# A change to a kernel

A Trainium2 kernel in raw Bass. Each change is traced through the code before it is run; then its result is given, and at the end why.

## The inputs

From the reference program:

~~~python
D_MODEL = 1024
BATCH = 1
SEQ = 256
DEPTH = 2
N_HEADS = 8
N_KV_HEADS = 2
HEAD_DIM = 64
GQA_GROUP = N_HEADS // N_KV_HEADS
ATTN_WIDTH = N_HEADS * HEAD_DIM
KV_WIDTH = N_KV_HEADS * HEAD_DIM
WINDOW = 128
BLOCK = 128
ROPE_THETA = 500000.0
ROT_DIM = HEAD_DIM // 4
POOL_SIZES = (2, 4, 8, 16)
POOL_WIDTH = D_MODEL // 2
POOL_GROUP = POOL_WIDTH // len(POOL_SIZES)
N_BRANCHES = 2
IN_WIDTH = ATTN_WIDTH + 2 * KV_WIDTH + POOL_WIDTH + N_BRANCHES * D_MODEL
D_FF = 2816
EPS = 1e-6
SSD_D_INNER = D_MODEL
SSD_HEADDIM = 64
SSD_HEADS = SSD_D_INNER // SSD_HEADDIM
SSD_GROUPS = 2
SSD_HPG = SSD_HEADS // SSD_GROUPS
SSD_STATE = 128
SSD_CONV = 4
SSD_CHUNK = 128
SSD_CONV_DIM = SSD_D_INNER + 2 * SSD_GROUPS * SSD_STATE
RET_HEADS = 4
RET_QK_DIM = 128
RET_HEAD_V = D_MODEL // RET_HEADS
RET_CHUNK = 128
ROPE_BASE = 10000.0
ATT_Q_HEADS = 16
ATT_KV_HEADS = 2
ATT_GROUP = ATT_Q_HEADS // ATT_KV_HEADS
ATT_HEAD_DIM = D_MODEL // ATT_Q_HEADS
ATT_BLOCK = 128
REL_BUCKETS = 32
def setup_inputs(seed=0):
    out = dict(first_inputs(seed))
    for name, value in second_inputs(seed + 1).items():
        if name != "x":
            out[name + "_2"] = value
    return out
def setup_inputs(seed=0):
    import zlib
    import numpy as np
    out = dict(_drawn_inputs(seed))
    spreads = {}
    factors = {'b_gate': 5.766, 'attn_sink': 8.0, 'attn_sinks_2': 6.973}
    for name, (base, spread) in spreads.items():
        noise = np.random.default_rng([zlib.crc32(name.encode()), seed]).standard_normal(out[name].shape)
        drawn = base * np.exp(spread * noise) if base else spread * noise
        out[name] = __import__('jax').numpy.asarray(drawn.astype(out[name].dtype))
    for name, factor in factors.items():
        out[name] = (out[name] * factor).astype(out[name].dtype)
    return out
~~~

## The kernel

This version passes the check below. Parts that the changes do not touch are left out, as marked.

~~~python
from contextlib import ExitStack
import numpy as np
import concourse.bass as bass
from concourse import mybir
ALU = mybir.AluOpType
ACT = mybir.ActivationFunctionType
AX = mybir.AxisListType
F32 = mybir.dt.float32
F32R = mybir.dt.float32r
ds = bass.ds
P = 128
EPS = 1e-6
SLOTS = 4
# ... lines 14 to 29 left out
    def use(self, name, i=0):
        return self.at[name, i]
MIXER_UNITS = (21, 56)
WORK = (
    [("pool", 2), ("mixp", 2), ("qkT", 3), ("scores00", 4), ("scores01", 4), ("probsT00", 4), ("probsT01", 4),
# ... lines 35 to 41 stand in the diff
    [("turn_r", 4), ("turn_s", 4), ("turn_y", 4)],
)
CHUNKS = (
    [("q", (0,)), ("kv", (1,)), ("p", (0,)), ("gate", (1, 0, 1)), ("pv0", (0,)), ("gate_b", (1,)), ("br_p", (1, 1)),
     ("br_a", (0, 1))],
# ... lines 47 to 51 left out
def tables(depth):
    def every(of):
        return [[((b, l, name), n) for name, n in of[b]] for b in range(2) for l in range(depth)]
    norms = []
    for b in range(2):
        for l in range(depth):
# ... lines 58 to 63 left out
        if not b:
            norms.append(((b, depth - 1, "final"), 2))
    chunks = Table(2, every(CHUNKS))
    last = {}
    for b in range(2):
        for l in range(depth):
# ... lines 70 to 72 left out
        last=last,
        work=Table(4, every(WORK)),
# ... lines 75 to 80 left out
def build(nc, a):
    depth, dm, d_ff = a["ffn1_w1"].shape
# ... lines 83 to 89 left out
    first_unit, n = {}, 0
    for b, l, name in stages:
        first_unit[b, l, name] = n
# ... lines 93 to 101 left out
    with ExitStack() as ctx:
        def sb(name, shape, dt=F32):
            return ctx.enter_context(nc.sbuf_tensor(name, shape, dt))
        def sem(name):
            return ctx.enter_context(nc.semaphore(name))
# ... lines 107 to 114 left out
        after = nc.alloc_sbuf_tensor_at("after", [P, 16, 2, P], F32, offset=nc.sbuf_base - 2 * kd * 2 * P * 4)
        ident = sb("ident", [P, P])
        field = sb("field", [P, 14400])
# ... lines 118 to 120 left out
        causal = sb("causal", [P, 3 * P])
# ... lines 122 to 150 left out
        wide_work = ctx.enter_context(nc.psum_tensor("work", [P, 4, 512], F32))
        work = [wide_work[:, i, :] for i in range(4)]
        acc = [ctx.enter_context(nc.psum_tensor(f"acc{i}", [P, 512], F32)) for i in range(4)]
        def view(at, *shape):
# ... lines 155 to 157 left out
            return field[:, at:at + n].rearrange(f"p ({' '.join(names)}) -> p {' '.join(names)}",
                                                 **dict(zip(names, shape)))
        A = dict(
# ... lines 161 to 180 left out
        S = dict(rows=view(2048, 2, 1536), padded=view(5120, 12, 2 * P + 3), z=view(2048, 2, dm), cb=view(4096, 2, 3 * P),
                 conv=lambda t: view(11776 + 256 * t if t < 10 else 9216 + 256 * (t - 10), 2 * P),
                 skip=view(7168, 2, dm), xdt=view(5120, 2, dm), gate=view(9728, 2, dm), seg=view(11776, 6, 2 * P), scaled=view(13312, dm),
                 y=view(7168, 2, dm))
        heads16 = lambda at: sm[:, at:at + 32].rearrange("p (r h) -> p r h", r=2)
# ... lines 186 to 191 stand in the diff
        ret_var, ret_rstd = sm[:, 448:456], sm[:, 456:464]
        top = sm[:, 0:16].rearrange("p (r h) -> p r h", r=2)
        minus_top = sm[:, 16:32].rearrange("p (r h) -> p r h", r=2)
        total = sm[:, 32:48].rearrange("p (r h) -> p r h", r=2)
        sink_e = sm[:, 48:64].rearrange("p (r h) -> p r h", r=2)
# ... lines 197 to 200 left out
        unit_used = [sem(f"unit_used{s}") for s in range(SLOTS)]
        work_filled = [sem(f"work_filled{i}") for i in range(4)]
        work_read = [sem(f"work_read{i}") for i in range(4)]
# ... lines 204 to 214 left out
        blk_loaded = sem("blk_loaded")
# ... lines 216 to 233 left out
        ret_rstd_ready = sem("ret_rstd_ready")
        ret_ready = sem("ret_ready")
        dt_abs_ready = sem("dt_abs_ready")
        dt_exp_ready = sem("dt_exp_ready")
        da_ready = sem("da_ready")
# ... lines 239 to 245 stand in the diff
        y_done = sem("y_done")
        y_ready = sem("y_ready")
        h_ready = sem("h_ready")
        h_added = sem("h_added")
        half_summed = sem("half_summed")
# ... lines 251 to 270 left out
        hidden_turned = sem("hidden_turned")
        hidden_hi = sem("hidden_hi")
        hidden_split = sem("hidden_split")
        post_scaled = sem("post_scaled")
        exponent_set = sem("exponent_set")
# ... lines 276 to 283 stand in the diff
            return short.get(pos, UNIT)
        def raw_count(pos):
            return pos % RAWS, pos // RAWS + 1
        def used_count(pos, r=1):
            slot, n = unit_count(pos)
            return slot, n * 2 + (r + 1)
# ... lines 290 to 297 left out
        def half_count(stage, r):
            block, l, name = stages[stage]
            if name == "m":
                slot, n = used_count(first_unit[stages[stage + 1]] - 2, r)
                return unit_used[slot], n
            return half_summed, 2 * (2 * (depth * block + l) + (name == "f2")) + r + 1
# ... lines 304 to 311 left out
        def ffn_count(block, l, name, per):
            return per * (2 * (depth * block + l) + (name == "f2"))
# ... lines 314 to 316 left out
        def ffn_index(block, l, name):
            return 2 * (depth * block + l) + (name == "f2")
# ... lines 319 to 331 left out
        def _(sp):
            def load(pos, parts):
                at, _ = raw_count(pos)
                if pos >= RAWS:
                    slot, n = used_count(pos - RAWS)
                    sp.wait_ge(unit_used[slot], n)
# ... lines 338 to 355 left out
            def small(block, l, name):
# ... lines 357 to 359 left out
                if name == "f2":
                    sp.dma_start(vec[:, 0:8], a["gain1"][l + (depth * block + 1)]).then_inc(gain1_loaded, 16)
# ... lines 362 to 370 left out
            def mixer_small(block, l):
                if not block:
                    for dst, src in ((band, "band"), (window, "window")):
                        sp.dma_start(dst, a[src]).then_inc(blk_loaded, 16)
                    sp.dma_start(pool_w, a["pool_w"][l].rearrange("g c d -> c g d")) \
                        .then_inc(blk_loaded, 16)
# ... lines 377 to 466 left out
            def constants(j):
                if j:
                    return
                sp.dma_start(field[0:32, 4096:4112], a["rel_bias_2"]).then_inc(consts_loaded, 16)
                sp.dma_start(field[0:32, 4200:4584], a["one_hot"]).then_inc(consts_loaded, 16)
                sp.dma_start(field[0:16, 4600:4984], a["unseen"]).then_inc(consts_loaded, 16)
                sp.dma_start(causal[:, :], a["causal"]).then_inc(consts_loaded, 16)
# ... lines 474 to 476 left out
            def second_block(j):
                if j == 1:
                    for dst, src in ((decay, a["decay"]), (rope2, a["rope2"])):
                        sp.dma_start(dst, src).then_inc(blk_loaded, 16)
                    sp.wait_ge(scratch_stored, 16 * PIECES)
                if 2 <= j < 6:
                    g = j - 2
                    sp.dma_start(rel_bias[:, 4 * g:4 * g + 4, :],
                                 bass.AP(a["scratch"].tensor, P - 1 + 4 * g * 3 * P * P,
                                         [[3 * P - 1, P], [3 * P * P, 4], [1, 2 * P]])) \
                        .then_inc(blk_loaded, 16)
# ... lines 488 to 499 left out
        def _(pool):
# ... lines 501 to 521 left out
            for block in range(2):
                for l in range(depth):
                    for name in ("f1", "m", "f2"):
# ... lines 525 to 528 left out
                                inverse(0, l, 0, r)
                        if block and name == "m":
                            inverse(1, l, 0, 0)
                            pool.wait_ge(ret_var_ready, l + 1)
                            nc.gpsimd.tensor_tensor(ret_rstd, ret_var, minus_half[:, :], ALU.pow) \
# ... lines 534 to 546 stand in the diff
                                .then_inc(rs_ready, 1)
                        if block:
                            for r in range(2):
                                mean_scale(block, l, "post_" + name, r)
                if not block:
                    for r in range(2):
                        mean_scale(0, depth - 1, "final", r)
        @block_.tensor
        def _(pe):
            for s in range(SLOTS):
                pe.sem_inc(unit_used[s], 2)
# ... lines 558 to 569 left out
            def turn(block, l, name, src, pairs, wait):
                for i in pairs:
                    bank, n = count("work", block, l, name, i)
                    wait(i)
                    pe.wait_ge(work_read[bank], n)
                    transposes(bank, src, 2 * i * P).then_inc(work_filled[bank], 1)
            def turned(block, l, name, i):
                bank, n = count("work", block, l, name, i)
                pe.wait_ge(work_read[bank], n + 1)
# ... lines 579 to 591 left out
            def first_chunk(stage, pos, out, early=lambda: None):
                turn_at = 4 if not stage else 7 if stages[stage] == (1, 0, "f1") else 6
                for r in range(2):
                    for q in range(2):
# ... lines 596 to 609 left out
                        last.then_inc(unit_used[slot], 1)
            def ffn(block, name, l):
# ... lines 612 to 615 left out
                def gate_up_turned(pos, step, q):
                    slot, n = unit_count(pos + q)
                    pe.wait_ge(unit_split[slot], n + 1)
                    for s in range(2):
# ... lines 620 to 635 left out
                        last.then_inc(unit_used[slot], 1)
                def gate_up_rows(pos, q, r):
# ... lines 638 to 645 left out
                    last.then_inc(unit_used[slot], 1)
# ... lines 647 to 673 left out
                def down(pos, step, r, k0=0, first=False, end=False):
# ... lines 675 to 680 left out
                    down_part(pos, r, 1, k0, first, end).then_inc(unit_used[slot], 1)
# ... lines 682 to 720 left out
                down_part(u + 3 * steps - 1, 1, 1, 2, end=True).then_inc(unit_used[slot], 1)
                if at == 2:
                    turn_h(stage + 1, 0)
            def part(block, l, name, i, q, pos, r, x, kts=4, cols=512, units=2, turn_name=None):
# ... lines 725 to 735 left out
                last.then_inc(unit_used[slot], 1)
# ... lines 737 to 740 left out
            def project_out(block, l, pos):
                def rows(c, q, r, turn_name=None):
# ... lines 743 to 753 left out
                    last.then_inc(unit_used[slot], 1)
# ... lines 755 to 764 left out
            def fill(block, l, name, i=0):
                bank, n = count("work", block, l, name, i)
                pe.wait_ge(work_read[bank], n)
                return work[bank], work_filled[bank]
# ... lines 769 to 782 left out
            def probs_turned(block, l, g, r, e):
                nk = key_tiles(block, r)
                for hp in range(4):
                    bank, filled = fill(block, l, f"probsT{g}{r}", hp)
# ... lines 787 to 791 left out
                    last.then_inc(filled, 1)
# ... lines 793 to 808 left out
            def turn_mixed(block, l, c):
                turn(block, l, "turn_y", mixed2 if block else A["gate"][0], (2 * c, 2 * c + 1), lambda i: pe.wait_ge(
                    mixed_ready, events(block, l, (4, 4), 2 * c + 2)))
            def mixer1(l):
# ... lines 813 to 826 left out
                pe.wait_ge(blk_loaded, events(0, l, (48, 48), 48))
                pair, n = chunk_count(0, l, "p")
                pe.wait_ge(chunk_read[pair], n)
                for i in range(2):
                    bank, filled = fill(0, l, "pool", i)
# ... lines 832 to 837 left out
                    last.then_inc(filled, 1)
                rows("gate", 0, 1, 0)
                for i in range(2):
                    bank, filled = fill(0, l, "mixp", i)
# ... lines 842 to 845 left out
                    last.then_inc(filled, 1)
                rows("gate", 0, 1, 1)
                pe.wait_ge(rows_ready, events(0, l, ROWS, 1))
                for i in range(3):
                    bank, n = count("work", 0, l, "qkT", i)
                    pe.wait_ge(work_read[bank], n)
                    src, c = (A["qk"], 2 * i * P) if i < 2 else (A["kk"].rearrange("p r g n -> p r (g n)"), 0)
                    transposes(bank, src, c).then_inc(work_filled[bank], 1)
# ... lines 854 to 878 left out
            def mixer2(l):
# ... lines 880 to 883 left out
                def transposed(name, src, tiles, k0=0):
                    for i in range(tiles // 2):
                        bank, n = count("work", 1, l, name, k0 + i)
                        pe.wait_ge(work_read[bank], n)
                        transposes(bank, src, 2 * i * P).then_inc(work_filled[bank], 1)
# ... lines 889 to 903 left out
                for i in range(4):
                    bank, filled = fill(1, l, "decay", i)
# ... lines 906 to 908 left out
                    nc.tensor.matmul(bank[:, 2 * P:3 * P], R["qT"][:, 4 + i, P:2 * P], R["qT"][:, i, P:2 * P],
                                     start=True, stop=True).then_inc(filled, 1)
# ... lines 911 to 932 left out
                for i in range(4):
                    r, hp = divmod(i, 2)
                    bank, filled = fill(1, l, "ret", i)
                    for s in range(2):
                        hd = 2 * hp + s
                        turned(1, l, "decay", hd)
                        v = slice(hd * 256, hd * 256 + 256)
                        last = nc.tensor.matmul(bank[:, s * 256:(s + 1) * 256], R["w"][:, hd, r * P:(r + 1) * P],
                                                R["v"][:, 0, v], start=True, stop=not r)
                        if r:
                            last = nc.tensor.matmul(bank[:, s * 256:(s + 1) * 256], R["w"][:, hd, 2 * P:3 * P],
                                                    R["v"][:, 1, v], start=False, stop=True)
                    last.then_inc(filled, 1)
# ... lines 946 to 969 left out
                both("gate_a1", 0, 1, 28)
                chunk("xbc", 0, 30)
                chunk("xbc", 1, 32)
                chunk("xbc", 2, 34)
# ... lines 974 to 980 stand in the diff
                        bank, n = count("work", 1, l, "xbcT", i)
                        pe.wait_ge(work_read[bank], n)
                        transposes(bank, S["rows"], 2 * i * P).then_inc(work_filled[bank], 1)
                pe.wait_ge(out_split, l + 1)
# ... lines 985 to 994 left out
                def turn_xs(c):
                    pe.wait_ge(xc_ready, 3 * l + c + 1)
                    for r in range(2):
                        bank, filled = fill(1, l, "xsT", 2 * c + r)
                        for t in range(4):
                            last = nc.tensor.transpose(bank[:, t * P:(t + 1) * P],
                                                       S["conv"](4 * c + t)[:, r * P:(r + 1) * P], ident[:, :])
                        last.then_inc(filled, 1)
# ... lines 1003 to 1006 left out
                pe.wait_ge(xc_ready, 3 * l + 3)
                for g in range(2):
                    b, c = S["conv"](8 + g), S["conv"](10 + g)
                    bank, filled = fill(1, l, "cb", g)
# ... lines 1011 to 1023 stand in the diff
                        bank, filled = fill(1, l, "mid", g)
                        nc.tensor.matmul(bank[:, :], S["cb"][:, g, 2 * P:3 * P], S["scaled"][:, g * 512:(g + 1) * 512],
                                         start=True, stop=True).then_inc(filled, 1)
                def weigh(hd):
                    pair, n = count("chunks", 1, l, "ys", hd // 8)
                    if hd % 8 == 0:
                        pe.wait_ge(chunk_read[pair], n * 2)
                    pe.wait_ge(seg_ready, l * 16 + (hd + 1))
                    c, v = (hd % 8) * 64, slice(hd * 64, hd * 64 + 64)
                    w = S["seg"][:, hd % 6, :]
# ... lines 1034 to 1058 stand in the diff
                chunk("br_s", 0, 48, yt, "turn_s")
                both("br_s", 1, 0, 50, yt)
                turn_mixed(1, l, 0)
                both("br_s", 1, 1, 50, yt)
                project_out(1, l, m + 52)
            for block in range(2):
                for l in range(0, depth):
# ... lines 1066 to 1069 left out
        def _(act):
            def split(pos):
# ... lines 1072 to 1076 left out
                act.wait_ge(unit_used[slot], n * 2)
# ... lines 1078 to 1086 left out
            def turn_hi(block, l, name, pairs, dst, k0, scale):
                for i in pairs:
                    bank, n = count("work", block, l, name, i)
                    act.wait_ge(work_filled[bank], n)
# ... lines 1091 to 1103 left out
            def square_out(stage, pos, r):
                slot, n = used_count(pos, r)
                summed, m = half_count(stage, r)
                for c in range(2):
                    if c:
                        act.wait_ge(unit_used[slot], n)
# ... lines 1110 to 1131 left out
            def silu(u, j, r):
                slot, n = used_count(u + 3 * j if j else u + 1, r)
                act.wait_ge(unit_used[slot], n)
                nc.scalar.activation(act_gate[:, r, :], work[2 + r][:, 0:NARROW], ACT.Silu,
                                     scale=rs[:, r:r + 1]).then_inc(silu_ready, 1)
            def enter(stage, end=None):
# ... lines 1138 to 1145 left out
                if name == "f1":
                    act.wait_ge(gain1_loaded, l * 16 + (16 + 16 * depth * block))
                if name == "m":
                    act.wait_ge(vec_loaded, 32 * (depth * block + l) + 32)
# ... lines 1150 to 1183 left out
            def ffn(block, name, l):
# ... lines 1185 to 1199 left out
                def copy_part(dst, step, s, copied):
                    slot, n = used_count(u + 3 * step, s)
                    act.wait_ge(unit_used[slot], n)
# ... lines 1203 to 1248 left out
            def take(block, l, name, i, pos, parts, func=ACT.Copy):
                pair, _ = count("chunks", block, l, name, i)
                for r in range(2):
                    slot, n = used_count(pos, r)
                    act.wait_ge(unit_used[slot], n)
# ... lines 1254 to 1256 left out
            def copy_bank(block, l, name, i, dst):
                bank, n = count("work", block, l, name, i)
                act.wait_ge(work_filled[bank], n)
                nc.scalar.copy(dst, work[bank][:, :].rearrange("p (t n) -> p t n", t=2)).then_inc(work_read[bank], 1)
# ... lines 1261 to 1288 left out
            def copy_probs(block, l, g, r, e):
                n = 2 * P * key_tiles(block, r)
                for hp in range(4):
                    bank, m = count("work", block, l, f"probsT{g}{r}", hp)
                    act.wait_ge(work_filled[bank], m)
                    nc.scalar.copy(e(g, r, hp).rearrange("p s n -> p (s n)"), work[bank][:, 0:n]).then_inc(work_read[bank], 1)
# ... lines 1295 to 1339 left out
            def mixer2(l):
# ... lines 1341 to 1377 left out
                nc.scalar.activation(a_exp, row[:, 16:32], ACT.Exp).then_inc(dt_exp_ready, 1)
# ... lines 1379 to 1408 left out
                slot, n = used_count(m + 25)
                act.wait_ge(unit_used[slot], n)
# ... lines 1411 to 1420 left out
                rows("xbc", 0, 31, S["rows"])
                through(37)
                rows("xbc", 1, 33, S["rows"])
                through(39)
                rows("xbc", 2, 35, S["rows"])
                through(40)
                def take_xbc(i):
                    bank, n = count("work", 1, l, "xbcT", i)
                    act.wait_ge(work_filled[bank], n)
                    for t in range(2):
                        w = vec[:, 88 + 2 * i + t:89 + 2 * i + t]
                        nc.scalar.activation(S["conv"](2 * i + t), work[bank][:, t * 256:(t + 1) * 256], ACT.Copy, scale=w)
                    nc.scalar.copy(S["padded"][:, 2 * i:2 * i + 2, 3:2 * P + 3],
                                   work[bank][:, :].rearrange("p (t n) -> p t n", t=2)).then_inc(work_read[bank], 1)
                act.wait_ge(padded_ready, l + 1)
# ... lines 1436 to 1444 stand in the diff
                        last = nc.scalar.activation(S["conv"](t), S["conv"](t), ACT.Silu, bias=vec[:, 40 + t:41 + t])
                    last.then_inc(xc_ready, 1)
                conv_silu(0)
                through(44)
                rows("z", 0, 41, S["z"], ACT.Silu)
                through(45)
                conv_silu(1)
                through(46)
                conv_silu(2)
# ... lines 1454 to 1465 stand in the diff
                decays(range(0, 3))
                through(47)
                decays(range(3, 6))
                decays(range(6, 9))
# ... lines 1470 to 1473 left out
                gate(1, l, "gate_s", 0, S["gate"][:, :, 0:512], 8)
# ... lines 1475 to 1477 left out
                turn_hi(1, l, "turn_s", range(4), yt_hi, 0, [gain("s") + t for t in range(kd)])
                squares(S["y"], 6, field[:, 2048:3072].bitcast(mybir.dt.bfloat16))
                through(51)
                gate(1, l, "gate_s", 1, S["gate"][:, :, 512:1024], 10)
                through(54)
                turn_hi(1, l, "turn_y", range(2), yt_hi, 0, 0.5)
                through(55)
                turn_hi(1, l, "turn_y", range(2, 4), yt_hi, 0, 0.5)
                through(57)
                enter(number[1, l, "f2"], "post")
            for block in range(2):
                for l in range(0, depth):
# ... lines 1490 to 1493 left out
        def _(dve):
# ... lines 1495 to 1497 left out
            for i in range(4):
                dve.sem_inc(work_read[i], 1)
            for i in range(2):
                dve.sem_inc(chunk_read[i], 2)
            def split(pos):
# ... lines 1503 to 1508 left out
                nc.vector.tensor_tensor(w_lo[:, at, 0:n], raw[:, at, 0:n], w_hi[:, slot, 0:n].bitcast(F32),
                                        ALU.subtract).then_inc(unit_split[slot], 1)
            def split_half(pos, i):
                c = slice(i * UNIT // 2, (i + 1) * UNIT // 2)
                dve.wait_ge(hi_split[pos] if i else first_hi, 1 if i else pos + 1)
                nc.vector.tensor_tensor(w_lo[:, pos, c], raw[:, pos, c], w_hi[:, pos, c].bitcast(F32),
                                        ALU.subtract).then_inc(unit_split[pos] if i else first_split, 1)
            def turn_lo(block, l, name, pairs, hi, lo, k0, scale):
                for i in pairs:
# ... lines 1518 to 1525 left out
                    last.then_inc(work_read[bank], 1)
# ... lines 1527 to 1537 left out
            def summed(stage, pos, r, c):
                slot, n = used_count(pos, r)
                half_sem, m = half_count(stage, r)
                if c:
                    dve.wait_ge(unit_used[slot], n)
# ... lines 1543 to 1570 left out
            def norm_final(r):
                n = norm_count(0, depth - 1, "final", r)
                dve.wait_ge(squared, squared_count(0, depth - 1, "final", r))
# ... lines 1574 to 1584 left out
            def enter(stage, end=None, by=0.5):
                block, l, name = stages[stage]
                u = first_unit[block, l, name]
                if name == "f1":
                    dve.wait_ge(gain1_loaded, l * 16 + (16 + 16 * depth * block))
                if name == "m":
                    dve.wait_ge(vec_loaded, 32 * (depth * block + l) + 32)
# ... lines 1592 to 1625 left out
            def ffn(block, name, l):
# ... lines 1627 to 1630 left out
                def hidden_halves():
                    dve.wait_ge(hidden_hi, steps_before + 1)
                    nc.vector.tensor_tensor(yt_lo[:, 2:4, :], acc[3][:, :].rearrange("p (t n) -> p t n", t=2),
                                            yt_hi[:, 2:4, :].bitcast(F32), ALU.subtract).then_inc(hidden_split, 1)
# ... lines 1635 to 1646 left out
                def hidden_low(step):
                    dve.wait_ge(hidden_hi, steps_before + (step + 1))
                    k = hidden_slot(step)
                    nc.vector.tensor_tensor(yt_lo[:, k:k + 2, :], hid_t, yt_hi[:, k:k + 2, :].bitcast(F32),
                                            ALU.subtract).then_inc(hidden_split, 1)
                def hidden_row(r):
                    dve.wait_ge(hidden_hi, steps_before + (steps + r))
                    k = slice(r * P, (r + 1) * P)
                    nc.vector.tensor_tensor(yt_lo[:, 2:4, k], work[r][:, 0:2 * P].rearrange("p (t n) -> p t n", t=2),
                                            yt_hi[:, 2:4, k].bitcast(F32), ALU.subtract).then_inc(hidden_split, 1)
# ... lines 1657 to 1697 left out
            def add_bias(block, l, name, i, pos, g, slot_, c, rows=range(2)):
                pair, _ = count("chunks", block, l, name, i)
                for r in rows:
                    slot, n = used_count(pos, r)
                    dve.wait_ge(unit_used[slot], n)
# ... lines 1703 to 1710 left out
            def mask_scores(block, l, g, r, e, by_head, sink):
                cols = P * key_tiles(block, r)
                for hp in range(4):
                    bank, n = count("work", block, l, f"scores{g}{r}", hp)
                    dve.wait_ge(work_filled[bank], n)
                    piece = e(g, r, hp)[:, :, 0:cols]
                    nc.vector.scalar_tensor_tensor(
                        piece, work[bank][:, :].rearrange("p (s n) -> p s n", s=2)[:, :, 0:cols], 64 ** -0.5,
                        by_head(r, slice(4 * (hp // 2) + hp % 2, 4 * (hp // 2) + hp % 2 + 3, 2)), ALU.mult, ALU.add).then_inc(work_read[bank], 1)
                    dve.wait_ge(work_read[bank], n + 1)
# ... lines 1721 to 1726 left out
                nc.vector.tensor_tensor(sink_e[:, r, :], sink, top[:, r, :], ALU.subtract).then_inc(tops_ready, 1)
# ... lines 1728 to 1735 left out
            def gated(block, l, name, c, pos, g, k, rows=range(2)):
                pair, _ = count("chunks", block, l, name, c)
                dve.wait_ge(gate_ready, events(block, l, GATES, k))
                for r in rows:
                    slot, n = used_count(pos, r)
                    dve.wait_ge(unit_used[slot], n)
# ... lines 1742 to 1744 left out
            def mixer1(l):
# ... lines 1746 to 1759 left out
                heads = [A["qk"][:, r, :].rearrange("p (h d) -> p h d", d=64) for r in range(2)]
# ... lines 1761 to 1778 left out
                dve.wait_ge(blk_loaded, events(0, l, (48, 48), 48))
# ... lines 1780 to 1806 left out
            def mixer2(l):
# ... lines 1808 to 1817 left out
                tt, stt, ts = nc.vector.tensor_tensor, nc.vector.scalar_tensor_tensor, nc.vector.tensor_scalar
                through(6)
                dve.wait_ge(blk_loaded, 48 * depth + 96)
# ... lines 1821 to 1843 left out
                stt(dt_abs, dt_x, -1.0, dt_x, ALU.mult, ALU.max).then_inc(dt_abs_ready, 1)
                through(11)
                bank, n = count("work", 1, l, "rqkT", 3)
                dve.wait_ge(work_filled[bank], n)
                place_k(B["kk"], lambda r: B["k"][:, r, :]).then_inc(rows_ready, 1)
                through(12)
                for i in range(4):
                    bank, n = count("work", 1, l, "decay", i)
                    dve.wait_ge(work_filled[bank], n)
                    tt(R["w"][:, i, 0:2 * P], work[bank][:, 0:2 * P], decay[:, i, :], ALU.mult)
                    tt(R["w"][:, i, 2 * P:3 * P], work[bank][:, 2 * P:3 * P], decay[:, i, 0:P], ALU.mult) \
                        .then_inc(work_read[bank], 1)
# ... lines 1856 to 1861 left out
                for i in range(4):
                    bank, n = count("work", 1, l, "ret", i)
                    dve.wait_ge(work_filled[bank], n)
# ... lines 1865 to 1870 left out
                ts(ret_var, mv[:, :, 1], EPS, None, ALU.add).then_inc(ret_var_ready, 1)
                for i in range(4):
                    r, hp = divmod(i, 2)
                    bank, n = count("work", 1, l, "ret", i)
                    for s in range(2):
                        hd = 2 * hp + s
                        last = ts(R["v"][:, r, hd * 256:(hd + 1) * 256], work[bank][:, s * 256:(s + 1) * 256],
                                  mv[:, 2 * i + s, 0:1], None, ALU.subtract)
                    last.then_inc(work_read[bank], 1)
# ... lines 1880 to 1884 left out
                for i in range(4):
                    bank, n = count("work", 1, l, "ret", i)
                    dve.wait_ge(work_read[bank], n + 1)
# ... lines 1888 to 1915 left out
                tt(yt_lo[:, 0:4, :], B["oT"], yt_hi[:, 0:4, :].bitcast(F32), ALU.subtract).then_inc(out_split, 1)
# ... lines 1917 to 1920 left out
                nc.vector.memset(S["padded"][:, :, 0:3], 0.0).then_inc(padded_ready, 1)
                through(35)
                dve.wait_ge(dt_exp_ready, l + 1)
                mark(ts(dt_z, dt_e, 2.0, None, ALU.add))
# ... lines 1925 to 1927 left out
                mark(tt(dt_z, dt_z, dt_e, ALU.mult))
                settle()
                mark(tt(dt_z2, dt_z, dt_z, ALU.mult))
                settle()
                mark(ts(dt_q, dt_z2, 1.0 / 17, None, ALU.mult))
                settle()
                for k in range(15, 1, -2):
                    mark(stt(dt_q, dt_q, 1.0 / k, dt_z2, ALU.add, ALU.mult))
                    settle()
                mark(stt(dt_q, dt_q, 1.0, dt_z, ALU.add, ALU.mult))
                settle()
                mark(ts(dt, dt_x, 0.0, None, ALU.max))
                settle()
                mark(stt(dt, dt_q, 2.0, dt, ALU.mult, ALU.add))
                settle()
                stt(da, dt, -1.0, a_exp.unsqueeze(1).broadcast_to([P, 2, 16]), ALU.mult, ALU.mult).then_inc(da_ready, 1)
# ... lines 1944 to 1949 stand in the diff
                x, y = S["padded"], S["conv"]
                def convolve(g):
                    for i in (2 * g, 2 * g + 1):
                        bank, n = count("work", 1, l, "xbcT", i)
                        dve.wait_ge(work_read[bank], n + 1)
                    for tap in range(3):
                        for t in range(4 * g, 4 * g + 4):
                            w = vec[:, 52 + 12 * tap + t:53 + 12 * tap + t]
                            last = stt(y(t), x[:, t, tap:tap + 2 * P], w, y(t), ALU.mult, ALU.add)
# ... lines 1959 to 1963 left out
                def mix_a(c):
# ... lines 1965 to 1968 left out
                    mark(tt(g[0], g[0], g[1], ALU.add))
# ... lines 1970 to 1980 left out
                def rows_xs(c):
                    for r in range(2):
                        bank, n = count("work", 1, l, "xsT", 2 * c + r)
                        dve.wait_ge(work_filled[bank], n)
                        src = work[bank][:, :].rearrange("p (h d) -> p h d", h=8)
                        put = lambda k: S[k][:, r, c * 512:(c + 1) * 512].rearrange("p (h d) -> p h d", h=8)
                        by = lambda v: v.unsqueeze(2).broadcast_to([P, 8, 64])
                        mark(tt(put("xdt"), src, by(dt[:, r, 8 * c:8 * c + 8]), ALU.mult))
# ... lines 1989 to 1994 stand in the diff
                for g in range(2):
                    bank, n = count("work", 1, l, "cb", g)
                    dve.wait_ge(work_filled[bank], n)
                    if not g:
                        dve.wait_ge(work_filled[count("work", 1, l, "cb", 1)[0]], count("work", 1, l, "cb", 1)[1])
                    blocks = work[bank][:, 0:3 * P].rearrange("p (i q) -> p i q", i=3)[:, 0:3:2, :]
                    tt(S["cb"][:, g, 0:2 * P].rearrange("p (i q) -> p i q", i=2), blocks,
                       causal[:, 0:P].unsqueeze(1).broadcast_to([P, 2, P]), ALU.mult)
                    nc.vector.tensor_copy(S["cb"][:, g, 2 * P:3 * P], work[bank][:, P:2 * P]) \
                        .then_inc(work_read[bank], 1)
                by_head = lambda k, n: factors[:, k:k + n].unsqueeze(2).broadcast_to([P, n, 64])
                in_heads = lambda x: x.rearrange("p (h d) -> p h d", d=64)
                def carry(g):
                    bank, n = count("work", 1, l, "mid", g)
                    dve.wait_ge(work_filled[bank], n)
                    c = slice(g * 512, (g + 1) * 512)
                    tt(in_heads(S["scaled"][:, c]), in_heads(work[bank][:, :]), by_head(16 + 8 * g, 8), ALU.mult) \
                        .then_inc(work_read[bank], 1)
                    dve.wait_ge(work_read[bank], n + 1)
# ... lines 2014 to 2023 stand in the diff
                    settle()
                    dve.wait_ge(y_done, l * 16 + 8 * (g + 1))
                    for r in range(2):
                        tt(S["y"][:, r, c], acc[2 * pair + r][:, :], S["skip"][:, r, c], ALU.add) \
                            .then_inc(chunk_read[pair], 1)
                def outputs(g):
# ... lines 2030 to 2036 left out
                    for r in range(2):
                        last = tt(S["y"][:, r, c], S["y"][:, r, c], S["z"][:, r, c], ALU.mult)
                    last.then_inc(y_ready, 1)
                through(46)
                for g in range(2):
                    bank, n = count("work", 1, l, "cb", g)
                    dve.wait_ge(work_read[bank], n + 1)
                dve.wait_ge(factors_ready, l + 1)
                settle()
                tt(in_heads(S["scaled"]), in_heads(S["xdt"][:, 0, :]), by_head(0, 16), ALU.mult) \
# ... lines 2047 to 2054 left out
                add_bias(1, l, "gate_s", 0, m + 45, S["gate"][:, :, 0:512], 0, 0, (0,))
                weights(range(6, 8))
                add_bias(1, l, "gate_s", 0, m + 45, S["gate"][:, :, 0:512], 0, 0, (1,))
# ... lines 2058 to 2067 left out
                ts(ms[:, 2:4], sq[:, 6:8], EPS, None, ALU.add).then_inc(mean_ready, 1)
# ... lines 2069 to 2075 left out
                for c in range(2):
                    pair, _ = count("chunks", 1, l, "br_s", c)
                    for r in range(2):
                        slot, n = used_count(m + 49 + 2 * c, r)
                        dve.wait_ge(unit_used[slot], n)
# ... lines 2081 to 2085 left out
                    for r in range(2):
                        g = [x[:, r, c * half:(c + 1) * half] for x in (mixed2, gs)]
                        tt(g[0], g[0], g[1], ALU.add).then_inc(mixed_ready, 1)
# ... lines 2089 to 2105 left out
        return np.ascontiguousarray(both.reshape(2, P, 2, n).transpose(1, 0, 2, 3), dtype=f)
# ... lines 2107 to 2130 left out
def kernel(**inputs):
# ... lines 2132 to 2134 left out
    depth = x["ffn1_w1"].shape[0]
# ... lines 2136 to 2155 left out
    aps = {n: nc.dram_tensor(f"{n}_dram", v.shape, mybir.dt.from_np(v.dtype), kind="ExternalInput").ap()
           for n, v in arrays.items()}
    aps["out"] = nc.dram_tensor("out_dram", x["x"].shape, F32, kind="ExternalOutput").ap()
    aps["scratch"] = nc.dram_tensor("scratch_dram", (16, P, 3 * P), F32, kind="Internal").ap()
# ... lines 2160 to 2162 left out
~~~

## The check

Each version is built for the chip and then run in the instruction-level simulator with its race detector on. The run must end, and the outputs must be finite and agree with the reference within bounds. A version can fail by a data race, a semaphore race, a deadlock, NaN or inf, wrong values, a read of memory that it has not written, or a refusal by the build. The simulator fills memory that was never written with NaN and refuses most reads of bytes that still belong to an earlier tile.

## Change 1, to the kernel above

~~~diff
--- before.py
+++ after.py
@@ -35,7 +35,7 @@
      ("turn_y", 4)],
     [("rqkT", 4), ("decay", 4), ("qkT", 5), ("scores00", 4), ("ret", 4), ("probsT00", 4), ("scores01", 4), ("turn_r", 4),
      ("probsT01", 4), ("scores10", 4), ("scores11", 4), ("probsT10", 4), ("probsT11", 4),
-     ("acs", 1), ("xbcT", 6), ("xsT", 4), ("cb", 2), ("seg", 6), ("mid", 2), ("seg_late", 10), ("turn_s", 4), ("turn_y", 4)],
+     ("acs", 1), ("xbcT", 6), ("xsT", 4), ("cb", 2), ("mid", 2), ("turn_s", 4), ("turn_y", 4)],
 )
 SPLITS = (
     [("mixp", 2), ("turn_y", 4)],
@@ -186,6 +186,8 @@
         dt_x, dt_e, dt_z, dt_z2, dt_q, dt, da = (heads16(96 + 32 * i) for i in range(7))
         dt_abs = heads16(480)
         factors = sm[:, 320:352]
+        starts = heads16(224)
+        sums = field[0:16, 8256:8512]
         a_exp = sm[:, 352:368]
         bn = sm[:, 384:432].rearrange("p (i n) -> p i n", i=8)
         mv = sm[:, 432:448].rearrange("p (i n) -> p i n", i=8)
@@ -239,7 +241,11 @@
         padded_ready = sem("padded_ready")
         conv_ready = sem("conv_ready")
         xc_ready = sem("xc_ready")
+        sums_ready = sem("sums_ready")
+        sums_stored = sem("sums_stored")
+        sums_loaded = [sem(f"sums_loaded{i}") for i in range(4)]
         after_ready = sem("after_ready")
+        decay_ready = sem("decay_ready")
         factors_ready = sem("factors_ready")
         scaled_ready = sem("scaled_ready")
         seg_ready = sem("seg_ready")
@@ -276,8 +282,6 @@
         stored = sem("stored")
         def count(kind, block, l, name, i=0):
             return T[kind].use((block, l, name), i)
-        def seg_use(hd):
-            return ("seg", hd) if hd < 6 else ("seg_late", hd - 6)
         def unit_count(pos):
             return pos % SLOTS, pos // SLOTS + 1
         def width(pos):
@@ -534,13 +538,12 @@
                                 .then_inc(ret_rstd_ready, 1)
                             for g, r in ((0, 1), (1, 0), (1, 1)):
                                 inverse(1, l, g, r)
-                            pool.wait_ge(da_ready, l + 1)
-                            slot, n = used_count(first_unit[1, l, "m"] + 39)
-                            pool.wait_ge(unit_used[slot], n)
+                            pool.wait_ge(sums_ready, l + 1)
                             for hd in range(16):
-                                nc.gpsimd.tensor_tensor(after[:, hd, :, :],
-                                                        causal[:, 2 * P:3 * P].unsqueeze(1).broadcast_to([P, 2, P]),
-                                                        da[:, :, hd:hd + 1].broadcast_to([P, 2, P]), ALU.mult) \
+                                if hd % 4 == 0:
+                                    pool.wait_ge(sums_loaded[hd // 4], 16 * (l + 1))
+                                nc.gpsimd.tensor_tensor(after[:, hd, :, :], after[:, hd, :, :],
+                                                        starts[:, :, hd:hd + 1].broadcast_to([P, 2, P]), ALU.subtract) \
                                     .then_inc(after_ready, 1)
                             pool.wait_ge(mean_ready, mean_count(1, l, "s"))
                             nc.gpsimd.tensor_tensor(rp[:, :], ms[:, 2:4], minus_half[:, 0:2], ALU.pow) \
@@ -974,7 +977,9 @@
                 pe.wait_ge(da_ready, l + 1)
                 bank, filled = fill(1, l, "acs")
                 nc.tensor.matmul(bank[:, 0:16], causal[:, 2 * P:3 * P], da[:, 0, :], start=True, stop=True)
-                nc.tensor.matmul(bank[:, 16:32], causal[:, 0:P], da[:, 1, :], start=True, stop=True) \
+                nc.tensor.matmul(bank[:, 16:32], causal[:, 0:P], da[:, 1, :], start=True, stop=True)
+                nc.tensor.matmul(bank[0:16, 32:32 + P], da[:, 0, :], causal[:, 2 * P:3 * P], start=True, stop=True)
+                nc.tensor.matmul(bank[0:16, 32 + P:32 + 2 * P], da[:, 1, :], causal[:, 0:P], start=True, stop=True) \
                     .then_inc(filled, 1)
                 def turn_xbc(pairs):
                     for i in pairs:
@@ -1011,13 +1016,6 @@
                     nc.tensor.matmul(bank[:, 0:2 * P], b[:, 0:P], c, start=True, stop=True)
                     nc.tensor.matmul(bank[:, 2 * P:3 * P], b[:, P:2 * P], c[:, P:2 * P], start=True, stop=True) \
                         .then_inc(filled, 1)
-                def segment(hd):
-                    bank, filled = fill(1, l, *seg_use(hd))
-                    pe.wait_ge(after_ready, l * 16 + (hd + 1))
-                    past = causal[:, 0:P]
-                    nc.tensor.matmul(bank[:, 0:P], after[:, hd, 0, :], past, start=True, stop=True)
-                    nc.tensor.matmul(bank[:, P:2 * P], after[:, hd, 1, :], past, start=True, stop=True) \
-                        .then_inc(filled, 1)
                 def carried():
                     pe.wait_ge(scaled_ready, l + 1)
                     for g in range(2):
@@ -1034,25 +1032,21 @@
                     nc.tensor.matmul(acc[2 * pair][:, c:c + 64], w[:, 0:P], S["xdt"][:, 0, v], start=True, stop=True)
                     nc.tensor.matmul(acc[2 * pair + 1][:, c:c + 64], w[:, P:2 * P], S["xdt"][:, 1, v], start=True,
                                      stop=True).then_inc(y_done, 1)
-                def heads(weighed, begun):
-                    for hd in weighed:
+                def heads(hds):
+                    for hd in hds:
                         weigh(hd)
-                    for hd in begun:
-                        segment(hd)
-                heads((), range(0, 3))
                 half("gate_s", 0, 0, 44, 0)
-                heads((), range(3, 6))
                 half("gate_s", 0, 0, 44, 1)
                 carried()
-                heads(range(0, 3), range(6, 9))
+                heads(range(0, 3))
                 half("gate_s", 0, 1, 44, 0)
-                heads(range(3, 6), range(9, 12))
+                heads(range(3, 6))
                 half("gate_s", 0, 1, 44, 1)
-                heads(range(6, 8), range(12, 14))
+                heads(range(6, 8))
                 half("gate_s", 1, 0, 46, 0)
-                heads(range(8, 11), range(14, 16))
+                heads(range(8, 11))
                 half("gate_s", 1, 0, 46, 1)
-                heads(range(11, 16), ())
+                heads(range(11, 16))
                 half("gate_s", 1, 1, 46, 0)
                 turn(1, l, "turn_s", S["y"], range(4), lambda i: pe.wait_ge(y_ready, 2 * l + (1 + i // 2)))
                 half("gate_s", 1, 1, 46, 1)
@@ -1436,9 +1430,20 @@
                 for i in range(4):
                     take_xbc(i)
                 through(41)
+                act.wait_ge(sums_ready, l + 1)
+                act.wait_ge(blk_loaded, 48 * depth + 96)
+                act.dma_start(bass.AP(a["scratch"].tensor, 0, [[2 * P, 16], [1, 2 * P]]), sums) \
+                    .then_inc(sums_stored, 16)
                 for i in range(4, 6):
                     take_xbc(i)
                 through(43)
+                act.wait_ge(sums_stored, 16 * (l + 1))
+                slot, n = used_count(m + 39)
+                act.wait_ge(unit_used[slot], n)
+                for i in range(4):
+                    act.dma_start(after[:, 4 * i:4 * i + 4, :, :],
+                                  bass.AP(a["scratch"].tensor, 8 * P * i, [[0, P], [2 * P, 4], [P, 2], [1, P]])) \
+                        .then_inc(sums_loaded[i], 16)
                 def conv_silu(g):
                     act.wait_ge(conv_ready, 3 * l + g + 1)
                     for t in range(4 * g, 4 * g + 4):
@@ -1454,12 +1459,11 @@
                 rows("z", 1, 43, S["z"], ACT.Silu)
                 def decays(hds):
                     for hd in hds:
-                        bank, n = count("work", 1, l, *seg_use(hd))
-                        act.wait_ge(work_filled[bank], n)
+                        act.wait_ge(after_ready, l * 16 + (hd + 1))
                         if hd >= 6:
                             act.wait_ge(y_done, l * 16 + (hd - 5))
-                        w = S["seg"][:, hd % 6, :]
-                        nc.scalar.activation(w, work[bank][:, 0:2 * P], ACT.Exp).then_inc(work_read[bank], 1)
+                        w = S["seg"][:, hd % 6, :].rearrange("p (r q) -> p r q", r=2)
+                        nc.scalar.activation(w, after[:, hd, :, :], ACT.Exp).then_inc(decay_ready, 1)
                 bank, n = count("work", 1, l, "acs")
                 act.wait_ge(work_read[bank], n + 1)
                 nc.scalar.activation(factors, factors, ACT.Exp).then_inc(factors_ready, 1)
@@ -1944,6 +1948,10 @@
                 through(39)
                 bank, n = count("work", 1, l, "acs")
                 dve.wait_ge(work_filled[bank], n)
+                ts(sums[:, 0:P], work[bank][0:16, 32:32 + P], -1.0, None, ALU.mult)
+                nc.vector.tensor_copy(sums[:, P:2 * P], work[bank][0:16, 32 + P:32 + 2 * P])
+                ts(starts[:, 0, :], work[bank][:, 0:16], -1.0, None, ALU.mult)
+                nc.vector.tensor_copy(starts[:, 1, :], work[bank][:, 16:32]).then_inc(sums_ready, 1)
                 nc.vector.tensor_copy(factors, work[bank][:, 0:32]).then_inc(work_read[bank], 1)
                 dve.wait_ge(work_read[bank], n + 1)
                 through(40)
@@ -1989,6 +1997,7 @@
                         tt(put("skip"), src, by(row[:, 32 + 8 * c:40 + 8 * c]), ALU.mult).then_inc(work_read[bank], 1)
                 settle()
                 dve.wait_ge(conv_ready, 3 * l + 3)
+                dve.wait_ge(sums_stored, 16 * (l + 1))
                 rows_xs(0)
                 through(45)
                 rows_xs(1)
@@ -2014,10 +2023,9 @@
                     mark(tt(S["skip"][:, 1, c], S["skip"][:, 1, c], S["scaled"][:, c], ALU.add))
                 def weights(hds):
                     for hd in hds:
-                        bank, n = count("work", 1, l, *seg_use(hd))
-                        dve.wait_ge(work_read[bank], n + 1)
+                        dve.wait_ge(decay_ready, l * 16 + (hd + 1))
                         w = S["seg"][:, hd % 6, :]
-                        tt(w, w, S["cb"][:, hd // 8, 0:2 * P], ALU.mult).then_inc(seg_ready, 1)
+                        stt(w, w, 1.0, S["cb"][:, hd // 8, 0:2 * P], ALU.min, ALU.mult).then_inc(seg_ready, 1)
                 def skipped(g):
                     pair, _ = count("chunks", 1, l, "ys", g)
                     c = slice(g * 512, (g + 1) * 512)
~~~

### Trace

1. The diff, hunk by hunk.
 - WORK: `("seg", 6)` and `("seg_late", 10)` leave the second mixer's list; `mid` follows `cb`.
 - Views: `starts = heads16(224)` and `sums = field[0:16, 8256:8512]`.
 - Semaphores: `sums_ready`, `sums_stored`, `sums_loaded[0..3]`, `decay_ready`. `seg_use` goes.
 - Pool: `after` is no longer built from `causal` and `da`, but updated in place as `after - starts`.
 - PE: two [16,128] matmuls join the `acs` bank at columns 32:160 and 160:288. `segment` goes, and `heads` only weighs.
 - ACT: one store of `sums` to `scratch`, four broadcast loads into `after`, and `decays` reading `after`.
 - DVE: four evacuations of `acs`, a wait on `sums_stored`, and `weights` waiting on `decay_ready` with a `min` by 1.0.

2. Bank rotation. With acs at position 0: xbcT 1-6, xsT 7-10, cb 11-12, mid 13-14, turn_s 15-18. The removed uses number 6 + 10 = 16, a multiple of four, so later stages keep their bank alignment. `mid` 0 at 13 reuses the bank of xsT at 9, and `turn_s` 0 at 15 that of cb 0 at 11. DVE increments `work_read` for both, and `fill` (for `mid`) and `turn` (for `turn_s`) wait for it. Counts come from the table, and every remaining name has one filler and its reader. This closes.

3. Arithmetic. `causal[:, 0:P]` is k<=q and `causal[:, 2P:3P]` acts as k>j, since their old product gave the sum over j<k<=q. For chunk 0, `sums` is -suffix[q] and `starts` is -suffix[j], so the difference is suffix[j]-suffix[q], the wanted sum. For chunk 1, prefix[q]-prefix[j] is also right. For j>q the value is positive where it used to be 0. The exponential can be large, even inf, but `stt(w, w, 1.0, ..., ALU.min, ALU.mult)` clamps it to 1 before the masked `cb` of 0. Whether an intermediate inf occurs depends on the sizes of dt and A, which are left out. A possible trouble stays open.

4. The `acs` bank. The new outputs use partitions 0:16 and columns up to 288, within 512 fp32. Every matmul is `start=True, stop=True`, so the clearing of written-bits over the bank (the Trainium skill, PSUM page) harms no open sum. `filled` now rides on the last of the four. DVE waits `work_filled`, reads, and increments `work_read` on its last read. fp32 operands and output partition 0 are legal.

5. Is `starts` free? Columns 224:256 are i=4 of the dt list, that is `dt_q`. Its last read is `stt(dt, dt_q, 2.0, dt, ...)`, followed by `settle()`, on DVE. For l=1, `dt_q` is rewritten only after DVE passed `decay_ready` for all 16 heads, which follows `after_ready` from Pool's last read. Closed.

6. Is `sums` free? `padded` spans 5120 to 5120+12*259 = 8228, so 8256 lies above it. `rows` ends at 5120, and `conv(10)` starts at 9216. `skip` covers 7168:9216, and DVE waits `sums_stored, 16 * (l + 1)` before `rows_xs(0)` writes it. Older attention views there are left out.

7. DRAM. The store writes 16 rows of 256; load i starts at 8*P*i = 1024*i, four heads of 256 elements, and its pattern [P,4,2,P] matches. `scratch` still served the rel_bias loads. `blk_loaded` totals 48*depth + 32 + 64 = 48*depth+96, exactly ACT's wait, so those reads have landed. ACT waits for `sums_stored` 16 or 32 before the loads, as the Trainium skill asks on its DMA page (a dependent DMA waits for the completion semaphore). The second layer's store follows ACT's waits on all `after_ready` of layer 0, each behind `sums_loaded`. Closed.

8. `after` in SBUF. ACT waits for unit m+39 before overwriting it, the guard Pool had. Pool waits `sums_loaded[hd // 4]` at hd 0, 4, 8, 12 and `sums_ready`. The last reader is now ACT's Exp at hd 15, and ACT's own `turn_hi` of `turn_s` waits for a bank that PE fills after `seg_ready` of hd 15, which DVE gives after `decay_ready` of hd 15. Closed.

9. Deadlock. ACT's store needs DVE past `through(39)` and PE's acs; neither needs ACT beyond `through(41)`. Pool needs only the loads. `decays` at hd 6 waits y_done 1, and PE weighs hd 0 after `seg_ready` 1. No cycle appears in the printed lines.

10. The waits lost with `segment`. `decays` used to wait `work_filled` of a seg bank. PE filled that bank after `turn_xs`, `cb` and their reads, and the Trainium skill says in its TensorE page that matmuls complete in program order. So that wait also proved that PE had finished reading `conv`. Which `conv` bytes does `seg` reuse? `seg=view(11776, 6, 2 * P)` is 11776:13312. `conv(t)` for t<10 is at 11776+256*t, so head slots 0-5 are exactly conv 0-5. `turn_xs(0)` reads conv 0-3 and `turn_xs(1)` reads conv 4-7.

11. Does the new wait cover that? `act.wait_ge(after_ready, l * 16 + (hd + 1))` comes from Pool, which waits for `sums_ready` and `sums_loaded` only; both precede `conv_silu`. The wait on `work_read` of acs is just as early. Of PE's later progress, ACT sees `rows("z", 1, 43, ...)`, unit 43 used, and the `through(47)` splits, which by slot reuse speak for about unit 42 or 43. For head 0, writing conv 0, that covers `turn_xs(0)` if it precedes unit 43. For heads 4 and 5, writing conv 4 and 5 (12800:13312), it covers `turn_xs(1)` only if PE issues that before unit 43 ends.

12. The calls of `turn_xs` lie in the left-out lines just ahead of `pe.wait_ge(xc_ready, 3 * l + 3)`. No printed ACT wait names an xsT or cb bank. `turn_xs(1)` needs xc_ready 2, given by `conv_silu(1)` after the first z rows are taken. No printed line makes unit 43 follow these transposes; if they come behind the z units, nothing orders Exp's write against PE's read.

13. DVE's other reuse: `scaled` at 13312:14336 covers conv 6-9, but DVE waits `work_read` of both cb banks, which follow `turn_xs` on PE. That guard survives; ACT's counterpart was removed.

14. Weighing. Steps 2 to 9 close, apart from the views left out in step 6. The strongest suspicion is a write-after-read race on conv 4 and 5 between ACT's `decays` and PE's `turn_xs(1)`, since the removed seg fill carried that order. It depends on hidden call placement. An intermediate inf from exp above the diagonal is second. The forecast is a data race, with moderate confidence.

Verdict before the run: it fails with a data race (chance of passing: 36 in 100).

### Result

The version produced NaN or inf.

~~~text
NonfiniteError: dt.float32@after_50_set:[[4096, 128], [1, 256]]_acted has 5338 nonfinite elements, 16.290283203125%
~~~

## Trying a fix

Step 3 left this open: the message's [1, 256] is one head of `after`, 4096 its partition step, and `_acted` the result of `ACT.Exp`. The 5338 nonfinite elements are 16.29 percent of 128 * 256. DVE's `ALU.min` by 1.0 comes too late, so the exponent needs the bound.

~~~diff
--- before.py
+++ after.py
@@ -543,4 +543,8 @@
                                 if hd % 4 == 0:
                                     pool.wait_ge(sums_loaded[hd // 4], 16 * (l + 1))
+                                nc.gpsimd.tensor_tensor(after[:, hd, :, :], after[:, hd, :, :],
+                                                        starts[:, :, hd:hd + 1].broadcast_to([P, 2, P]), ALU.min) \
+                                    .then_inc(after_ready, 1)
+                                pool.wait_ge(after_ready, l * 32 + (2 * hd + 1))
                                 nc.gpsimd.tensor_tensor(after[:, hd, :, :], after[:, hd, :, :],
                                                         starts[:, :, hd:hd + 1].broadcast_to([P, 2, P]), ALU.subtract) \
@@ -1460,5 +1464,5 @@
                 def decays(hds):
                     for hd in hds:
-                        act.wait_ge(after_ready, l * 16 + (hd + 1))
+                        act.wait_ge(after_ready, l * 32 + 2 * (hd + 1))
                         if hd >= 6:
                             act.wait_ge(y_done, l * 16 + (hd - 5))
~~~

`min(after, starts) - starts` is never above 0, so Exp stays at or below 1; unmasked differences are already nonpositive apart from rounding. `after_ready` now rises by 2 per head and 32 per layer, and its one printed reader follows. Pool's wait orders its two passes. The race that steps 10 to 12 suspect on `conv` 4 and 5 was hidden by the early stop and stays the main risk. Chance of passing: 66 in 100.

The patched version was refused by the build.

~~~text
AssertionError: tensor_tensor on nc.gpsimd: min with in0 dt.float32, in1 dt.float32 and out dt.float32 has no Pool-engine datapath: with a floating-point out the Pool engine runs only pow, or add, subtract and mult on floating-point inputs (neuron-cc: NCC_IBIR766 "the Pool engine only supports pow/add/subtract/mult for float TensorTensor", or NCC_IXCG966 / NCC_IXCG083 when in0 is a 32- or 64-bit integer); use nc.vector.tensor_tensor
  line 2172, in kernel: build(nc, aps)
  line 503, in build: @block_.gpsimd
  line 545, in _: nc.gpsimd.tensor_tensor(after[:, hd, :, :], after[:, hd, :, :],
~~~

### A second try, on top of the first

The first cause was not tested: the build refused the patch, since Pool has no float `min` for `tensor_tensor`. It allows `mult`. Entries with q < j are the ones that can be positive, and `causal[:, 0:P]` is 1 for j <= q and 0 elsewhere, the mask DVE puts on `cb`. Multiplying the finite difference by it gives exponent 0 there, as the old `segment` did, while rounding above 0 elsewhere stays tiny and is clamped by DVE. Step 10 also found a possibly lost order: `seg` reuses `conv` 0 to 5, and the removed seg banks told ACT that PE had passed `turn_xs`. No printed line shows that it still holds. One ACT wait on the filled `cb` bank 1, which PE issues after `turn_xs`, supplies it before the first Exp.

~~~diff
--- before.py
+++ after.py
@@ -544,9 +544,9 @@
                                     pool.wait_ge(sums_loaded[hd // 4], 16 * (l + 1))
                                 nc.gpsimd.tensor_tensor(after[:, hd, :, :], after[:, hd, :, :],
-                                                        starts[:, :, hd:hd + 1].broadcast_to([P, 2, P]), ALU.min) \
+                                                        starts[:, :, hd:hd + 1].broadcast_to([P, 2, P]), ALU.subtract) \
                                     .then_inc(after_ready, 1)
                                 pool.wait_ge(after_ready, l * 32 + (2 * hd + 1))
                                 nc.gpsimd.tensor_tensor(after[:, hd, :, :], after[:, hd, :, :],
-                                                        starts[:, :, hd:hd + 1].broadcast_to([P, 2, P]), ALU.subtract) \
+                                                        causal[:, 0:P].unsqueeze(1).broadcast_to([P, 2, P]), ALU.mult) \
                                     .then_inc(after_ready, 1)
                             pool.wait_ge(mean_ready, mean_count(1, l, "s"))
@@ -1472,4 +1472,6 @@
                 act.wait_ge(work_read[bank], n + 1)
                 nc.scalar.activation(factors, factors, ACT.Exp).then_inc(factors_ready, 1)
+                bank, n = count("work", 1, l, "cb", 1)
+                act.wait_ge(work_filled[bank], n)
                 decays(range(0, 3))
                 through(47)
~~~

Pool now runs only subtract and mult on floats, with its own wait between them, and Exp sees 0 above the diagonal. The old kernel had ACT wait at the same place for a seg bank that PE filled after `cb`, so the new wait should close no cycle. `after_ready` keeps 2 per head. Reuse of the `sums` bytes against left-out attention views, and precision of the differenced sums, remain the risks. Chance of passing: 76 in 100.

The patched version passed the check.

The run confirms that zeroing the discarded exponents before Exp, together with the added wait, suffices for the check; it was not run on a chip. The wait on `cb` bank 1 was not tested alone and rests on left-out calls of `turn_xs`. No message showed a race, so "was hidden by the early stop" is unproven. That wait also puts the first Exp behind PE's `cb`, whose operands `conv` 8 to 11 share no bytes with `seg`, so it is likely more order than needed; the masking pass is the cure.

## Why change 1 failed

The deciding rule is the check's: no result of an activation (`_acted` in the message) may be non-finite, even one that a later instruction would clamp. Before the change, the product of `causal` and `da` summed only over j < k <= q, so a discarded entry was 0 before Exp.

On a chip, inf clamped to 1 and multiplied by the `causal` zero in `cb` likely gives 0, so likely only the checker objects. This is not run.

The trace in hindsight. Step 3 reached the cause, "The exponential can be large, even inf", but left it open because the sizes of dt and A are not printed, and step 14 ranked it second. A clamp to 1.0 has a large effect only if positive exponents occur, and sums over up to 127 steps need an average of only about 0.7 each to overflow. The trace did not make that estimate.

Step 14 chose a race instead, from the removed wait that step 10 found and a placement of `turn_xs` that steps 11 and 12 left as a condition. Its sentence that steps 2 to 9 close, apart from the views of step 6, passes over what step 3 left open. No printed line put those transposes after the z units. The patched version adds a wait at that place, so its pass says nothing for or against the race; no run reported one. Step 14 should have ranked the overflow first and kept the race as the open point.

To carry over. When masked sums before an Exp are replaced by differences of running sums, work out the sign and length of the sum on the discarded side. Where it can grow large and positive, the mask or bound must come before the Exp if no intermediate may be non-finite.
